# A change to a kernel

A Trainium2 kernel in raw Bass. Each change is traced through the code before it is run; then its result is given, and at the end why.

## The inputs

From the reference program:

~~~python
D_MODEL = 1024
BATCH = 1
SEQ = 512
DEPTH = 1
MIX_WIDTH = D_MODEL
ATT_WIDTH = MIX_WIDTH // 2
GMLP_WIDTH = MIX_WIDTH - ATT_WIDTH
ATT_HEAD_DIM = 64
N_ATT_HEADS = ATT_WIDTH // ATT_HEAD_DIM
N_GMLP_GROUPS = 8
GMLP_GROUP_DIM = GMLP_WIDTH // N_GMLP_GROUPS
CHUNK = 128
Q_BLOCK = 128
D_FF = 2816
CONV_WIDTH = 3
EPS = 1e-6
Q_END = ATT_WIDTH
K_END = 2 * ATT_WIDTH
V_END = 3 * ATT_WIDTH
U_END = V_END + GMLP_WIDTH
G_END = U_END + GMLP_WIDTH
IN_COLS = G_END + N_ATT_HEADS
CHUNK_2 = 64
LEFT_CHUNKS = 8
BAND = (LEFT_CHUNKS + 1) * CHUNK_2
MLA_HEADS = 8
MLA_Q_RANK = 256
MLA_KV_RANK = 128
MLA_NOPE = 64
MLA_ROPE = 32
MLA_QK = MLA_NOPE + MLA_ROPE
MLA_V = 64
ROPE_THETA = 10000.0
CA_HEADS = 8
CA_HEAD_DIM = 64
REL_CLIP = 128
D_MIX = MLA_HEADS * MLA_V + CA_HEADS * CA_HEAD_DIM
D_IN = MLA_Q_RANK + MLA_KV_RANK + MLA_ROPE + 3 * CA_HEADS * CA_HEAD_DIM
N_MOD = 6
NEG_INF = -1e30
_drawn_inputs = setup_inputs
def setup_inputs(seed=0):
    out = dict(first_inputs(seed))
    for name, value in second_inputs(seed + 1).items():
        if name != "x":
            out[name + "_2"] = value
    return out
def setup_inputs(seed=0):
    import zlib
    import numpy as np
    out = dict(_drawn_inputs(seed))
    spreads = {}
    factors = {'norm_mix_g': 3.442,
     'gmlp_norm_g': 8.0,
     'norm_ffn_g': 4.451,
     'conv_b': 8.0,
     'g_attn_norm_2': 6.946,
     'g_q_latent_2': 8.0,
     'g_kv_latent_2': 5.34,
     'g_mla_q_2': 8.0,
     'g_mla_k_2': 8.0,
     'g_ca_q_2': 8.0,
     'g_ca_k_2': 8.0,
     'conv_b_2': 17.98,
     'g_mlp_norm_2': 6.337}
    for name, (base, spread) in spreads.items():
        noise = np.random.default_rng([zlib.crc32(name.encode()), seed]).standard_normal(out[name].shape)
        drawn = base * np.exp(spread * noise) if base else spread * noise
        out[name] = __import__('jax').numpy.asarray(drawn.astype(out[name].dtype))
    for name, factor in factors.items():
        out[name] = (out[name] * factor).astype(out[name].dtype)
    return out
~~~

## The kernel

This version passes the check below. Parts that the changes do not touch are left out, as marked.

~~~python
from contextlib import ExitStack
import numpy as np
import concourse.bass as bass
from concourse import mybir
ALU = mybir.AluOpType
ACT = mybir.ActivationFunctionType
F32 = mybir.dt.float32
F32R = mybir.dt.float32r
BF16 = mybir.dt.bfloat16
I32 = mybir.dt.int32
AX_X = mybir.AxisListType.X
P = 128
D = 1024
T = 512
KD = D // P
TB = T // P
# ... lines 17 to 22 stand in the diff
EPS = 1e-6
MLA_QK = 96
ROPE = 32
ROPE_THETA = 10000.0
REL_CLIP = 128
CHUNK = 2048
# ... lines 29 to 36 left out
SMALL_PAD = 128
# ... lines 38 to 42 left out
BASE1 = {}
BASE2 = {}
at = 0
for name, count in STREAM1:
    BASE1[name] = at
# ... lines 48 to 50 left out
for name, count in STREAM2:
    BASE2[name] = at
    at += count
# ... lines 54 to 60 stand in the diff
n_cols = 0
for name, count in [
    ("mix_g", KD), ("ffn_g", KD), ("final_g", KD), ("attn2_g", KD), ("mlp2_g", KD), ("gmlp_g", 4),
# ... lines 64 to 69 left out
def build(nc, xT, cols_in, stream1, down1, stream2, down2, ada, c_row, w_spatial_T, b_spatial_rows, positions, rel_tiles, outT):
    ctx = ExitStack()
    with ctx:
        def sem(name):
            return ctx.enter_context(nc.semaphore(name))
        def sb(name, shape, dt=F32, scope=ctx):
            return scope.enter_context(nc.sbuf_tensor(name, shape, dt))
        psum = ctx.enter_context(nc.psum_tensor("psum", [P, 8, 512], F32))
        bank = [psum[:, b, :] for b in range(8)]
# ... lines 79 to 86 left out
        ones = sb("ones", [P, P])
        eps_c = sb("eps_c", [P, 1])
# ... lines 89 to 97 left out
        raw = [sb(f"raw{s}", [P, CHUNK]) for s in range(2)]
# ... lines 99 to 101 left out
        scratch = [sb(f"scratch{s}", [P, T]) for s in range(4)]
# ... lines 103 to 105 left out
        q_trig, k_trig, ang, turn = [trig_room[:, T * b:T * b + T] for b in range(4)]
# ... lines 107 to 109 left out
        def col_at(name, a, b):
            c = COLS[name][0]
            return cols[a:b, c:c + 1]
# ... lines 113 to 115 left out
        with ExitStack() as s:
            v1 = sb("v1", [P, TB, 512], F32, s)
            u_sb = sb("u_sb", [P, 4, T], F32, s)
            q1 = sb("q1", [P, PAIRS, T], F32, s)
            k1 = sb("k1", [P, PAIRS, T], F32, s)
# ... lines 121 to 127 left out
            csil = sb("csil", [P, D], F32, s)
# ... lines 129 to 142 left out
        with ExitStack() as s:
            qlh = sb("qlh", [P, 2, T], F32R, s)
            qll = sb("qll", [P, 2, T], F32R, s)
            kvh = sb("kvh", [P, T], F32R, s)
            kvl = sb("kvl", [P, T], F32R, s)
            k_rope = sb("k_rope", [P, T], F32, s)
            v2 = sb("v2", [P, TB, 512], F32, s)
            prob2 = [sb(f"prob2{b}", [P, 2, T], F32, s) for b in range(4)]
            probT2 = [sb(f"probT2{b}", [P, 2, T], F32, s) for b in range(2)]
            neg_max2 = sb("neg_max2", [P, 64], F32, s)
# ... lines 153 to 164 stand in the diff
                rel = sb("rel", [P, HEADS, T], F32, s2)
            with ExitStack() as s2:
                mq = sb("mq", [P, HEADS, T], F32, s2)
                mk = sb("mk", [P, HEADS, T], F32, s2)
# ... lines 169 to 171 left out
        lo_done = sem("lo_done")
# ... lines 173 to 179 left out
        setup1, setup2 = sem("setup1"), sem("setup2")
        c_landed, csil_done, csil_moved = sem("c_landed"), sem("csil_done"), sem("csil_moved")
        class Stage:
            pass
        def sems(stage, *names):
            return [sem(f"{stage}_{x}") for x in names]
# ... lines 186 to 188 left out
            s.sq, s.acc, s.ss, s.rstd, s.tmp, s.hi, s.lo = sems(name, "sq", "acc", "ss", "rstd", "tmp", "hi", "lo")
# ... lines 190 to 192 left out
            s.mm, s.h = sems(name, "mm", "h")
# ... lines 194 to 197 left out
            s.mm, s.base, s.tap, s.conv, s.silu, s.gated, s.hi, s.lo = sems(name, "mm", "base", "tap", "conv", "silu", "gated", "hi", "lo")
# ... lines 199 to 205 left out
        p1.mm, p1.act, p1.dve, p1.u, p1.q = sems("p1", "mm", "act", "dve", "u", "q")
        p2 = Stage()
        p2.mm, p2.dve = sems("p2", "mm", "dve")
        forget = Stage()
        forget.act, forget.dve = sems("forget", "act", "dve")
        decay = Stage()
        decay.hi, decay.dve, decay.head = sems("decay", "hi", "dve", "head")
        gate = Stage()
        gate.sq, gate.sum, gate.rstd, gate.done = sems("gate", "sq", "sum", "rstd", "done")
# ... lines 215 to 221 stand in the diff
        mix.hi, mix.lo = sems("mix", "hi", "lo")
        trig = Stage()
        trig.dve, trig.act, trig.row = sems("trig", "dve", "act", "row")
        weighted_acc = sem("weighted_acc")
        rope = Stage()
# ... lines 227 to 253 stand in the diff
        NEXT_BANK = bank[3]
        TURN_BANKS = psum[:, 4:6, :]
        HEADS_BANKS = bank[6:8]
# ... lines 257 to 262 left out
        def unit(a, step):
            return a * STEPS + step
# ... lines 265 to 276 left out
        c_raw = k1[:, 0:D // T, :].rearrange("p k t -> p (k t)")
# ... lines 278 to 284 left out
        def rstd(j):
# ... lines 286 to 288 left out
        def _(sp):
            def chunk(source, j, n, slot, width, first=False):
                if not first:
                    sp.wait_ge(lo_done, n - 1)
                sp.dma_start(raw[slot][:, 0:width], source[bass.ds(j * P, P), 0:width]).then_inc(landed[slot], 16)
# ... lines 294 to 331 left out
            stream(stream1, 0, BASE1["up"] + 2, KF - 2, ada_up)
            for b in range(2):
                ada_tile(N_ADA - 2 + b, b)
# ... lines 335 to 341 stand in the diff
            for m in range(KD):
                sp.wait_ge(res_down2.h, m + 1)
                sp.dma_start(outT[m * P:(m + 1) * P, :], h[:, m, :]).then_inc(out_done, 16)
            sp.wait_ge(out_done, 16 * KD)
        @block.gpsimd
        def _(pool):
# ... lines 348 to 350 left out
            def lows(a, b, w=CHUNK):
                with pool.Fori(0, (b - a) // 2) as i:
                    for s in range(2):
                        low(i * 2 + (a + s), (a + s) % 2, w)
# ... lines 355 to 363 stand in the diff
                        ins = pool.tensor_tensor(wl[slot][:, part], raw[slot][:, part], wh[slot][:, part].bitcast(F32), ALU.subtract)
                    ins.then_inc(lo_done, 1)
            pool.memset(ones[:, :], 1.0).then_inc(setup1, 1)
            pool.memset(eps_c[:, :], EPS).then_inc(setup1, 1)
# ... lines 368 to 380 left out
            for n in range(2):
                for x in range(4):
                    part = slice(w * x, w * x + w)
# ... lines 384 to 387 left out
                    ins = pool.tensor_tensor(wl[n][:, part], raw[n][:, part], wh[n][:, part].bitcast(F32), ALU.subtract)
# ... lines 389 to 399 left out
            for x in range(4):
                part = slice(w * x, w * x + w)
                if x == 0:
                    pool.wait_ge(hi_done, n + 1)
                ins = pool.tensor_tensor(wl[n % 2][:, part], raw[n % 2][:, part], wh[n % 2][:, part].bitcast(F32), ALU.subtract)
# ... lines 405 to 415 left out
            def constant(ins):
                nonlocal made
                made += 1
                ins.then_inc(setup2, 1)
# ... lines 420 to 427 stand in the diff
                constant(pool.affine_select(out=t[:, :], in_=t[:, :], compare_op=ALU.not_equal, fill=1.0, base=0,
                                   pattern=[[-1, P]], channel_multiplier=1))
            constant(pool.memset(ones64[0:64, 0:64], 1.0))
            constant(pool.memset(ones64[64:P, 64:P], 1.0))
# ... lines 432 to 439 left out
        def _(act):
            def high(n, slot, i16=None):
# ... lines 442 to 445 left out
                else:
                    act.wait_ge(landed[slot], i16 + 16 * (n // 2 + 1))
                    act.activation(wh[slot][:, 0:w], raw[slot][:, 0:w], ACT.Copy).then_inc(hi_done, 1)
            def split_next(n, used, value, i=None, per=2):
                if n + 2 >= N_CHUNKS:
                    return
# ... lines 452 to 458 stand in the diff
                ins = act.activation(wh[m % 2][:, w * x:w * x + w], raw[m % 2][:, w * x:w * x + w], ACT.Copy)
                if x == 3:
                    ins.then_inc(hi_done, 1)
# ... lines 462 to 467 left out
            def rsqrt(out, mean_of, width, eps, done, count, times=1):
                act.activation(out, mean_of, ACT.Ln, bias=eps[:, :], scale=float(times * times) / width).then_inc(done, 1)
                act.wait_ge(done, count + 1)
                act.activation(out, out, ACT.Exp, scale=-0.5).then_inc(done, 1)
# ... lines 472 to 489 left out
            def attend(a, prob, probT, neg_max, row_sum, col0, beside=None, before=None):
                def turned(step):
                    V, w = unit(a, step - TURN_LAG), width(step - TURN_LAG)
                    act.wait_ge(att.pt, V + 1)
                    if V >= 2:
                        act.wait_ge(att.pv, V - 1)
                    act.activation(probT[V % 2][:, :, 0:w], TURN_BANKS[:, :, 0:w], ACT.Copy).then_inc(att.ptc, 1)
                for step in range(STEPS + LAG):
                    turning = TURN_LAG <= step < STEPS + TURN_LAG
                    if before is not None:
                        before(step)
                    if turning and a:
                        turned(step)
                    if step < STEPS:
                        V, w = unit(a, step), width(step)
                        if V >= 4:
                            act.wait_ge(att.pt, V - 3)
                        for e in range(2):
                            c = col0 + 2 * step + e
# ... lines 509 to 514 stand in the diff
                        beside(step)
                    if turning and a == 0:
                        turned(step)
                    if step > TB + LAG - 1 and (step - LAG) % TB == 0:
                        heads_high(a, (step - LAG) // TB - 1)
                heads_high(a, PAIRS - 1)
# ... lines 521 to 552 left out
            def up(L, base):
                act.preload_act_table(ACT.Silu)
                def four_tiles(i, base, i_landed=None, first=False):
                    def start(r):
                        act.wait_ge(L.mm, i * 4 + (r + 1))
                        act.activation(scratch[r][:, :], bank[r][:, :], ACT.Identity, bias=col(L.b, i * 4 + r),
                                       scale=col(L.w, i * 12 + (3 * r + 2))).then_inc(L.base, 1)
# ... lines 560 to 702 left out
            def head_square(out, tile, mm):
                act.wait_ge(p2.mm, mm)
                act.activation(out, tile, ACT.Square).then_inc(head.sq, 1)
            def head_root(job, width, ss_bank, times=1):
                act.wait_ge(head.ss, job + 1)
                if job >= 4:
                    act.wait_ge(head.done, job - 3)
                r = scratch[job % 4]
                act.activation(r[:, :], ss_bank[:, :], ACT.Ln, bias=(eps_c if times == 1 else eps64_c)[:, :],
                               scale=float(times * times) / width).then_inc(head.root, 1)
                act.wait_ge(head.root, job + 1)
# ... lines 714 to 722 stand in the diff
            head_root(JOB_KV, P, bank[4])
            head_root(JOB_QL, 2 * P, bank[5])
            act.wait_ge(head.pre, 1)
            act.activation(kvh[:, :], scratch[0][:, :], ACT.Copy).then_inc(lat.hi, 1)
# ... lines 727 to 730 left out
            for p in range(PAIRS + 1):
                if p < PAIRS:
                    for which in range(2):
# ... lines 734 to 736 left out
                        head_square(sq2[which][:, :], bank[c_bank(p) + which][:, :], P2["qk"[which]][p])
                    split_next(base + 2 + p, p2.mm, P2["k"][p])
                if p:
                    for which in range(2):
# ... lines 741 to 767 stand in the diff
            residual_down(res_down2, None, BASE2["down"])
        @block.vector
        def _(dve):
            def ada_sum(a):
                dve.wait_ge(ada_landed[a % 2], 16 * (a // 2 + 1))
                if a == ADA_EARLY:
                    dve.wait_ge(csil_moved, 2)
                for e in range(2):
                    c = csil[:, T * e:T * e + T] if a < ADA_EARLY else CSIL_HALVES[e][:, :]
                    part = ada_raw[:, a % 2, T * e:T * e + T]
                    dve.tensor_tensor_reduce(part, part, c, 1.0, 0.0, ALU.mult, ALU.add, mod_sum[:, e, a:a + 1]).then_inc(ada_red, 1)
# ... lines 779 to 892 left out
                        four_tiles(i, ())
            def heads_low(a, p):
# ... lines 895 to 901 stand in the diff
                            before(step)
                        V, w, c = unit(a, step), width(step), col0 + 2 * step
                        if a == 0:
                            for e in range(2):
                                dve.wait_ge(att.qk, 2 * V + e + 1)
                                dve.tensor_reduce(neg_max[:, c + e:c + e + 1], scores_banks(a, V)[e][:, 0:w], AX_X, ALU.max, negate=True).then_inc(att.max, 1)
                        elif a == 1:
                            dve.wait_ge(att.pt, V - 3)
                            for e in range(2):
                                dve.wait_ge(att.qk, 2 * V + e + 1)
                                dve.tensor_tensor_reduce(prob[V % 4][:, e, 0:w], scores_banks(a, V)[e][:, 0:w], rel[:, 2 * (step // TB) + e, T - w:T],
                                                         -1.0, FAR, ALU.add, ALU.min, neg_max[:, c + e:c + e + 1]).then_inc(att.max, 1)
# ... lines 914 to 920 stand in the diff
                        v = step - NORM_LAG
                        V, w, c = unit(a, v), width(v), col0 + 2 * v
                        dve.wait_ge(att.exp, 2 * V + 2)
                        dve.reciprocal(row_sum[:, c:c + 2], row_sum[:, c:c + 2]).then_inc(att.rinv, 1)
                        dve.wait_ge(att.rinv, V + 1)
                        dve.tensor_scalar(prob[V % 4][:, 0, 0:w], prob[V % 4][:, 0, 0:w], row_sum[:, c:c + 1], None, ALU.mult).then_inc(att.norm, 1)
# ... lines 927 to 932 stand in the diff
                    dve.wait_ge(mix.hi, e0 + e + 1)
                    dve.tensor_tensor(xl[:, tile0 + e, :], source(e)[:, :], xh[:, tile0 + e, :].bitcast(F32), ALU.subtract).then_inc(mix.lo, 1)
# ... lines 935 to 978 left out
            dve.wait_ge(gate.rstd, 2)
            for t in range(TB):
                groups = vg[:, t, :].rearrange("p (g d) -> p g d", g=HEADS)
# ... lines 982 to 992 stand in the diff
                dve.tensor_scalar(v1[:, t, :], bank[t][:, :], mix_col[:, t:t + 1], None, ALU.mult).then_inc(p1.dve, 1)
            dve.wait_ge(small_landed, 32)
            for t in range(4):
# ... lines 996 to 999 left out
                dve.tensor_tensor(scratch[t][:, :], scratch[t][:, :], u_sb[:, t, :], ALU.mult).then_inc(mixing.done, 1)
            def queries(p):
                dve.wait_ge(p1.mm, P1["q"][p])
                dve.scalar_tensor_tensor(q1[:, p, :], (bank[0] if p == 0 else NEXT_BANK)[:, :], HD ** -0.5, mix_row[:, :], ALU.mult, ALU.mult).then_inc(p1.q, 1)
# ... lines 1004 to 1016 stand in the diff
                    queries(p)
                if p < PAIRS and step % TB == 3:
                    keys(p)
            def beside(step):
# ... lines 1021 to 1073 left out
            dve.wait_ge(trig.row, 2)
            dve.wait_ge(rope.sq, 2)
            dve.tensor_tensor(k_rope[64:P, :], bank[1][64:P, :], k_trig[64:P, :], ALU.mult).then_inc(rope.dve, 1)
# ... lines 1077 to 1082 stand in the diff
            r = head_rstd(JOB_KV)
            dve.scalar_tensor_tensor(r[:, :], bank[0][:, :], col("kvl_g"), r[:, :], ALU.mult, ALU.mult).then_inc(head.pre, 1)
            r = head_rstd(JOB_QL)
# ... lines 1086 to 1095 left out
            for p in range(PAIRS):
                for which, (out, g) in enumerate(((cq, "cq_g"), (ck, "ck_g"))):
                    r = head_rstd(job_c(p, which))
                    dve.scalar_tensor_tensor(out[:, p, :], bank[c_bank(p) + which][:, :], col(g), r[:, :], ALU.mult, ALU.mult).then_inc(head.done, 1)
# ... lines 1100 to 1128 stand in the diff
            up(up2, False)
            residual_down(res_down2, 5)
        @block.tensor
        def _(pe):
            def split_product(out, lhs, rhs, first, last):
                for n, (a, b) in enumerate(((0, 0), (0, 1), (1, 0))):
                    ins = pe.matmul(out, lhs[a], rhs[b], start=first and n == 0, stop=last and n == 2)
                return ins
            def weights(slot, a, b):
                return wh[slot][:, a:b], wl[slot][:, a:b]
# ... lines 1139 to 1171 left out
            def attend(a, ready, scores, bias, v, prob, probT, ident, beside=None):
# ... lines 1173 to 1220 left out
            def out_begins(base, a, step):
                if step < STEPS:
                    return
                if step == STEPS:
                    pe.wait_ge(lo_done, base + 1)
                    if a == 0:
                        pe.wait_ge(mix.lo, 4)
                    else:
                        pe.wait_ge(heads.lo, PAIRS * a)
                    pe.wait_ge(att.exp, 2 * unit(a, STEPS - 1))
                first_out(base, a, PAIRS + step - STEPS)
# ... lines 1232 to 1410 left out
            def beside(step):
# ... lines 1412 to 1420 left out
            def head_sum(job, out, ones_of, squares):
                pe.wait_ge(head.sq, N_SQ[job])
                for n, sq in enumerate(squares):
                    ins = pe.matmul(out[:, :], ones_of[:, :], sq[:, :], start=n == 0, stop=n == len(squares) - 1)
                ins.then_inc(head.ss, 1)
            def last_sums():
                norm_sum(norm_attn2, 1, weighted_acc, KD + 2)
                pe.wait_ge(norm_final.acc, KD + 2)
                pe.matmul(SS_FINAL[:, :], ones[:, :], ss_final[:, :], start=True, stop=True).then_inc(norm_final.ss, 1)
            pe.wait_ge(lo_done, base + 1)
            normed_pair(bank[0:2], base % 2, p2.mm, norm_attn2, last_sums)
# ... lines 1432 to 1438 stand in the diff
                        pe.wait_ge(lat.lo, 3)
                    else:
                        pe.wait_ge(head.root, job_c(p - 1, which) + 1)
# ... lines 1442 to 1467 left out
            def chunked_ready(step):
                if step == 0:
                    pe.wait_ge(head.root, job_c(PAIRS - 1, 1) + 1)
                if step == 1:
                    pe.wait_ge(head.done, 2 * PAIRS)
                    pe.wait_ge(p2.dve, TB)
# ... lines 1474 to 1527 stand in the diff
def pair_chunks(w):
    n = w.shape[1] // PAIR_COLS
    return w.reshape(KD, P, n, PAIR_COLS).transpose(2, 1, 0, 3).reshape(n * P, CHUNK)
# ... lines 1531 to 1537 left out
def pad_columns(w, n):
    return np.concatenate([w, np.zeros((w.shape[0], n - w.shape[1]), w.dtype)], 1)
# ... lines 1540 to 1542 left out
def kernel(**inputs):
# ... lines 1544 to 1551 left out
    qk = np.concatenate([np.concatenate([w[:, P * p:P * p + P], w[:, 512 + P * p:512 + P * p + P]], 1) for p in range(PAIRS)], 1)
# ... lines 1553 to 1557 left out
    kvr = np.concatenate([w[:, 256:384], x, x, xs, xs], 1)
    ca = w[:, 416:]
    cqk = np.concatenate([np.concatenate([ca[:, P * p:P * p + P], ca[:, 512 + P * p:512 + P * p + P]], 1) for p in range(PAIRS)], 1)
# ... lines 1561 to 1568 stand in the diff
    parts = {}
    def features(name, a):
        parts[name] = a.reshape(-1, P).T
# ... lines 1572 to 1600 left out
    sign = np.concatenate([-np.ones(half, f32), np.ones(half, f32)])
    scale = f32(MLA_QK ** -0.5)
# ... lines 1603 to 1629 left out
~~~

## The check

Each version is built for the chip and then run in the instruction-level simulator with its race detector on. The run must end, and the outputs must be finite and agree with the reference within bounds. A version can fail by a data race, a semaphore race, a deadlock, NaN or inf, wrong values, a read of memory that it has not written, or a refusal by the build. The simulator fills memory that was never written with NaN and refuses most reads of bytes that still belong to an earlier tile.

## Change 1, to the kernel above

~~~diff
--- before.py
+++ after.py
@@ -17,6 +17,7 @@
 HEADS = 8
 HD = 64
 PAIRS = HEADS // 2
+STEPS = PAIRS * TB
 FF = 2816
 KF = FF // P
 UP_TILES = 2 * KF
@@ -54,7 +55,7 @@
 BASE2["down"] = at
 N_CHUNKS = at + N_DOWN
 def chunk_width(n):
-    if n == BASE1["f"]:
+    if n in (BASE1["f"], BASE2["mkv"]):
         return CHUNK // 2
     return DOWN_CHUNK if n >= BASE2["down"] or BASE1["down"] <= n < BASE1["down"] + N_DOWN else CHUNK
 COLS = {}
@@ -153,12 +154,15 @@
             row_sum2 = sb("row_sum2", [P, 64], F32, s)
             ident2 = sb("ident2", [P, P], F32, s)
             ident_b2 = sb("ident_b2", [P, P], BF16, s)
-            ones96 = sb("ones96", [P, P], F32, s)
+            ones_r = sb("ones_r", [P, P], F32R, s)
             ones64 = sb("ones64", [P, P], F32, s)
             chunk_b = sb("chunk_b", [P, P], BF16, s)
-            sb("to_row2", [P, SMALL_PAD + 2 * P], F32, s)
+            rq = sb("rq", [P, 2 * STEPS], F32, s)
+            sb("to_row2", [P, SMALL_PAD + 2 * P - 2 * STEPS], F32, s)
             sq2 = [sb(f"sq2{b}", [P, T], F32, s) for b in range(2)]
             sqk = [sb(f"sqk{b}", [P, T], F32, s) for b in range(2)]
+            rope_sq = sb("rope_sq", [P, T], F32R, s)
+            v3 = sb("v3", [P, TB, 512], F32, s)
             with ExitStack() as s2:
                 cq = sb("cq", [P, PAIRS, T], F32, s2)
                 ck = sb("ck", [P, PAIRS, T], F32, s2)
@@ -215,7 +219,8 @@
         mixing = Stage()
         mixing.mm, mixing.bias, mixing.done = sems("mixing", "mm", "bias", "done")
         att = Stage()
-        att.qk, att.max, att.exp, att.rinv, att.norm, att.pt, att.ptc, att.pv = sems("att", "qk", "max", "exp", "rinv", "norm", "pt", "ptc", "pv")
+        att.qk, att.raw, att.max, att.exp, att.rinv, att.norm, att.pt, att.ptc, att.pv = sems(
+            "att", "qk", "raw", "max", "exp", "rinv", "norm", "pt", "ptc", "pv")
         heads = Stage()
         heads.hi, heads.lo = sems("heads", "hi", "lo")
         mix = Stage()
@@ -227,27 +232,31 @@
         rope.dve, rope.sq = sems("rope", "dve", "sq")
         head = Stage()
         head.sq, head.ss, head.root, head.rstd, head.pre, head.done = sems("head", "sq", "ss", "root", "rstd", "pre", "done")
+        mla = Stage()
+        mla.mm, mla.sqq, mla.sqk, mla.ssq, mla.ssk, mla.root, mla.rstd, mla.rq, mla.q, mla.k, mla.v = sems(
+            "mla", "mm", "sqq", "sqk", "ssq", "ssk", "root", "rstd", "rq", "q", "k", "v")
         lat = Stage()
         lat.hi, lat.lo = sems("lat", "hi", "lo")
         P1 = {"u": [1, 2, 8, 9], "vg0": 3, "vg": [4, 5, 6, 7], "f": 10, "v0": 11, "v": [12, 13, 14, 15],
               "q": [16, 18, 20, 22], "k": [17, 19, 21, 23]}
-        P2 = {"kv": 1, "rope": 2, "ql": [3, 4], "q": [5, 7, 9, 11], "k": [6, 8, 10, 12], "v0": 13, "v": [14, 15, 16, 17],
-              "mq": [18 + 2 * x for x in range(HEADS)], "mk": [19 + 2 * x for x in range(HEADS)], "mv": [34, 35, 36, 37]}
+        P2 = {"kv": 1, "rope": 2, "ql": [3, 4], "q": [5, 7, 9, 11], "k": [6, 8, 10, 12], "v0": 13, "v": [14, 15, 16, 17]}
+        MLA = {name: n + 1 for n, name in enumerate(
+            ("k0", "q0", "q1", "k1", "q2", "q3", "k2", "q4", "q5", "v0", "k3", "v1", "v2", "v3", "q6", "q7"))}
+        MLA_BANKS = {"k0": bank[2], "q0": bank[3], "q1": bank[0], "k1": bank[1], "q2": bank[4], "q3": bank[5], "k2": bank[3], "q4": bank[0],
+                     "q5": bank[4], "v0": bank[2], "k3": bank[5], "v1": bank[1], "v2": bank[0], "v3": bank[4], "q6": bank[6], "q7": bank[4]}
         V2_BANKS = bank[4:6] + bank[0:2]
-        MV_BANKS = bank[4:6] + bank[2:4]
         JOB_KV, JOB_QL = 0, 1
         def job_c(p, which):
             return 2 + 2 * p + which
-        def job_m(hd, which):
-            return 2 + 2 * PAIRS + 2 * hd + which
         N_SQ = {}
-        for x in range(2 + 2 * PAIRS + 2 * HEADS):
+        for x in range(2 + 2 * PAIRS):
             N_SQ[x] = x + 1 + (x >= JOB_QL)
         def c_bank(p):
             return (6, 4, 0)[p % 3]
-        def m_bank(hd):
-            return (2, 0, 4)[hd % 3]
-        STEPS = PAIRS * TB
+        KEY_SUMS = bank[6]
+        QUERY_SUMS = bank[7]
+        square_q = sq2 + scratch[2:4]
+        EARLY = HEADS // 2
         NORM_LAG = 1
         TURN_LAG = 3
         LAG = 4
@@ -335,7 +344,7 @@
             stream(down1, BASE1["down"], 0, N_DOWN)
             base = N1 + N_DOWN
             for j in range(BASE2["out"] - base):
-                chunk(stream2, j, base + j, (base + j) % 2, CHUNK)
+                chunk(stream2, j, base + j, (base + j) % 2, chunk_width(base + j))
             stream(stream2, base, BASE2["out"] - base, KD // 2)
             stream(stream2, base, BASE2["up"] - base, KF)
             stream(down2, BASE2["down"], 0, N_DOWN)
@@ -355,9 +364,8 @@
                 if (b - a) % 2:
                     low(b - 1, (b - 1) % 2, w)
             def low_quarters(a, b):
-                w = CHUNK // 4
                 for n in range(a, b):
-                    slot = n % 2
+                    slot, w = n % 2, chunk_width(n) // 4
                     pool.wait_ge(hi_done, n + 1)
                     for x in range(4):
                         part = slice(w * x, w * x + w)
@@ -420,8 +428,7 @@
                 pool.wait_ge(setup2, made)
             constant(pool.memset(ident2[:, :], 0.0))
             constant(pool.memset(ident_b2[:, :], 0.0))
-            constant(pool.memset(ones96[0:96, :], 1.0))
-            constant(pool.memset(ones96[96:P, :], 0.0))
+            constant(pool.tensor_copy(ones_r[:, :], ones[:, :]))
             constant(pool.memset(ones64[:, :], 0.0))
             constant(pool.memset(chunk_b[:, :], 0.0))
             for t in (ident2, ident_b2):
@@ -452,7 +459,7 @@
                 act.wait_ge(used, value)
                 high(n + 2, n % 2, None if i is None else i * (16 * per // 2))
             def split_quarter(n, x, used, value):
-                m, w = n + 2, CHUNK // 4
+                m, w = n + 2, chunk_width(n + 2) // 4
                 if x == 0:
                     act.wait_ge(used, value)
                     act.wait_ge(landed[m % 2], 16 * (m // 2 + 1))
@@ -509,6 +516,8 @@
                             act.wait_ge(att.max, 2 * V + e + 1)
                             out = prob[V % 4][:, e, 0:w]
                             source, sign = (out, -1.0) if a == 1 else (scores_banks(a, V)[e][:, 0:w], 1.0)
+                            if a == 2:
+                                sign = rq[:, 2 * step + e:2 * step + e + 1]
                             act.activation(out, source, ACT.Exp, bias=neg_max[:, c:c + 1],
                                            scale=sign, accum_out=row_sum[:, c:c + 1]).then_inc(att.exp, 1)
                     if beside is not None:
@@ -714,9 +723,10 @@
                 act.activation(r[:, :], r[:, :], ACT.Exp, scale=-0.5).then_inc(head.rstd, 1)
             split_next(base, p2.mm, P2["rope"])
             head_square(sq2[0][:, :], bank[0][:, :], P2["kv"])
-            for b in range(2):
-                act.activation(sqk[b][64:P, :], bank[1][64:P, :], ACT.Square).then_inc(rope.sq, 1)
+            act.activation(sqk[0][64:96, :], bank[1][64:96, :], ACT.Square).then_inc(rope.sq, 1)
             split_next(base + 1, p2.mm, P2["ql"][1])
+            act.wait_ge(rope.sq, 1)
+            act.activation(rope_sq[64:96, :], sqk[0][64:96, :], ACT.Copy).then_inc(rope.sq, 1)
             head_square(sq2[1][:, :], bank[2][:, :], P2["ql"][0])
             act.wait_ge(norm_attn2.lo, 2 * KD)
             head_square(scratch[3][:, :], bank[3][:, :], P2["ql"][1])
@@ -741,27 +751,65 @@
                         x = job_c(p - 1, which)
                         head_root(x, HD, SS_BANKS[which], 1 if which else 8)
             split_next(base + 6, p2.mm, P2["v0"])
-            def next_chunk(step):
+            def square_head(hd):
+                act.wait_ge(mla.mm, MLA[f"q{hd}"])
+                if hd >= 4:
+                    act.wait_ge(mla.ssq, hd - 3)
+                act.activation(square_q[hd % 4][0:96, :], MLA_BANKS[f"q{hd}"][0:96, :], ACT.Square).then_inc(mla.sqq, 1)
+            def square_keys(p):
+                act.wait_ge(mla.mm, MLA[f"k{p}"])
+                if p >= 2:
+                    act.wait_ge(mla.ssk, p - 1)
+                act.activation(sqk[p % 2][:, :], MLA_BANKS[f"k{p}"][:, :], ACT.Square).then_inc(mla.sqk, 1)
+            def root_keys(p):
+                act.wait_ge(mla.ssk, p + 1)
+                if p >= 2:
+                    act.wait_ge(mla.k, p - 1)
+                r = scratch[p % 2]
+                act.activation(r[:, :], KEY_SUMS[:, :], ACT.Ln, bias=eps_c[:, :], scale=1.0 / MLA_QK).then_inc(mla.root, 1)
+                act.wait_ge(mla.root, p + 1)
+                act.activation(r[:, :], r[:, :], ACT.Exp, scale=-0.5).then_inc(mla.rstd, 1)
+            def root_heads(hd0, hd1):
+                part = slice(TB * hd0, TB * hd1)
+                act.wait_ge(mla.ssq, hd1)
+                rsqrt(rq[:, part], QUERY_SUMS[:, part], MLA_QK, eps_c, mla.rq, 0 if hd0 == 0 else 2)
+            def values(t):
+                act.wait_ge(mla.mm, MLA[f"v{t}"])
+                act.activation(v3[:, t, :], MLA_BANKS[f"v{t}"][:, :], ACT.Copy).then_inc(mla.v, 1)
+            def chunk_and_squares(step):
                 if 2 <= step < 6:
                     split_quarter(base + 7, step - 2, p2.mm, P2["v"][TB - 1])
-            attend(1, prob2, probT2, neg_max2, row_sum2, 0, next_chunk)
-            for hd in range(HEADS + 1):
-                if hd < HEADS:
-                    for which in range(2):
-                        x = job_m(hd, which)
-                        act.wait_ge(head.ss, x - 3 if hd else x - which)
-                        if which == 0:
-                            head_square(sq2[hd % 2][:, :], bank[m_bank(hd)][:, :], P2["mq"][hd])
-                        else:
-                            head_square(sqk[hd % 2][0:64, :], bank[m_bank(hd) + 1][0:64, :], P2["mk"][hd])
-                if hd:
-                    for which in range(2):
-                        head_root(job_m(hd - 1, which), MLA_QK, bank[6 + which])
-            def next_chunks(step):
-                if 2 <= step < 10:
-                    n, x = (step - 2) // 4, (step - 2) % 4
-                    split_quarter(base + 8 + n, x, p2.mm, (P2["mq"][HEADS - 1], P2["mv"][TB - 1])[n])
-            attend(2, prob2, probT2, neg_max2, row_sum2, 2 * STEPS, next_chunks)
+                if step == STEPS + 1:
+                    square_keys(0)
+                    square_head(0)
+                if step == STEPS + 2:
+                    square_head(1)
+                    square_keys(1)
+            attend(1, prob2, probT2, neg_max2, row_sum2, 0, chunk_and_squares)
+            square_head(2)
+            root_keys(0)
+            square_head(3)
+            square_keys(2)
+            square_head(4)
+            root_keys(1)
+            square_head(5)
+            root_heads(0, EARLY)
+            values(0)
+            square_keys(3)
+            root_keys(2)
+            values(1)
+            root_keys(3)
+            values(2)
+            values(3)
+            def heads_and_chunks(step):
+                if step < 2:
+                    square_head(6 + step)
+                if step == 3:
+                    root_heads(EARLY, HEADS)
+                if 4 <= step < 12:
+                    n, x = (step - 4) // 4, (step - 4) % 4
+                    split_quarter(base + 8 + n, x, mla.mm, (MLA["q7"], MLA["v3"])[n])
+            attend(2, prob2, probT2, neg_max2, row_sum2, 2 * STEPS, heads_and_chunks)
             residual_out(res_out2, norm_mlp2, BASE2["out"])
             norm_high(norm_mlp2, eps_c, 3, after_out(res_out2, norm_mlp2, BASE2["out"]))
             up(up2, BASE2["up"])
@@ -895,7 +943,7 @@
                 high, low = head_tiles(a, p)
                 dve.wait_ge(heads.hi, PAIRS * a + p + 1)
                 dve.tensor_tensor(low, HEADS_BANKS[p % 2][:, :], high.bitcast(F32), ALU.subtract).then_inc(heads.lo, 1)
-            def attend(a, prob, neg_max, row_sum, col0, before=None, beside=None):
+            def attend(a, prob, neg_max, row_sum, col0, before=None, beside=None, after=None):
                 for step in range(STEPS + LAG):
                     if step < STEPS:
                         if before is not None:
@@ -914,7 +962,9 @@
                         else:
                             b = (2, 0)[V % 2]
                             dve.wait_ge(att.qk, 2 * V + 2)
-                            dve.tensor_reduce(neg_max[:, c:c + 2], psum[:, b:b + 2, 0:w], AX_X, ALU.max, negate=True).then_inc(att.max, 2)
+                            dve.tensor_reduce(neg_max[:, c:c + 2], psum[:, b:b + 2, 0:w], AX_X, ALU.max, negate=True).then_inc(att.raw, 1)
+                            dve.wait_ge(att.raw, step + 1)
+                            dve.tensor_tensor(neg_max[:, c:c + 2], neg_max[:, c:c + 2], rq[:, 2 * step:2 * step + 2], ALU.mult).then_inc(att.max, 2)
                         if beside is not None:
                             beside(step)
                     if NORM_LAG <= step < STEPS + NORM_LAG:
@@ -927,6 +977,8 @@
                         dve.tensor_scalar(prob[V % 4][:, 1, 0:w], prob[V % 4][:, 1, 0:w], row_sum[:, c + 1:c + 2], None, ALU.mult).then_inc(att.norm, 1)
                     if step > TB + LAG and (step - LAG - 1) % TB == 0:
                         heads_low(a, (step - LAG - 1) // TB - 1)
+                    if after is not None and step >= STEPS:
+                        after(step)
                 heads_low(a, PAIRS - 1)
             def mix_low(e0, count, tile0, source):
                 for e in range(count):
@@ -982,11 +1034,6 @@
                 dve.tensor_tensor(groups, groups,
                                   vrs[:, HEADS * t:HEADS * t + HEADS].rearrange("p (g c) -> p g c", c=1).broadcast_to([P, HEADS, HD]),
                                   ALU.mult).then_inc(gate.done, 1)
-            dve.wait_ge(csil_done, 3)
-            dve.tensor_tensor(csil[:, :], csil[:, :], c_raw, ALU.mult).then_inc(csil_done, 1)
-            dve.wait_ge(csil_done, 4)
-            ada_sum(0)
-            ada_sum(1)
             dve.wait_ge(norm_mix.rstd, 4)
             for t in range(TB):
                 dve.wait_ge(p1.mm, P1["v"][t])
@@ -1004,13 +1051,18 @@
             def keys(p):
                 dve.wait_ge(p1.mm, P1["k"][p])
                 dve.tensor_tensor(k1[:, p, :], (bank[1] if p == 0 else NEXT_BANK)[:, :], mix_row[:, :], ALU.mult).then_inc(p1.dve, 1)
-            queries(0)
-            keys(0)
             def decay_head(hd):
                 if hd < HEADS:
                     dve.tensor_scalar(dec_k[hd % 4][:, :], dec_all[:, :], col("head_row", hd), None, ALU.mult).then_inc(decay.head, 1)
+            queries(0)
             decay_head(0)
             decay_head(1)
+            dve.wait_ge(csil_done, 3)
+            dve.tensor_tensor(csil[:, :], csil[:, :], c_raw, ALU.mult).then_inc(csil_done, 1)
+            dve.wait_ge(csil_done, 4)
+            ada_sum(0)
+            ada_sum(1)
+            keys(0)
             def next_keys(step):
                 p = step // TB + 1
                 if p < PAIRS and step % TB == 1:
@@ -1077,6 +1129,9 @@
             dve.tensor_tensor(turn[64:P, :], bank[1][0:64, :], k_trig[0:64, :], ALU.mult).then_inc(rope.dve, 1)
             dve.wait_ge(rope.dve, 2)
             dve.tensor_tensor(k_rope[64:P, :], k_rope[64:P, :], turn[64:P, :], ALU.add).then_inc(rope.dve, 1)
+            dve.tensor_tensor(rope_sq[96:P, :], sqk[0][64:96, :], rope_sq[64:96, :].bitcast(F32), ALU.subtract).then_inc(rope.dve, 1)
+            dve.wait_ge(rope.dve, 3)
+            dve.tensor_copy(k_rope[0:64, :], k_rope[64:P, :]).then_inc(rope.dve, 1)
             def head_rstd(job):
                 dve.wait_ge(head.rstd, job + 1)
                 return scratch[job % 4]
@@ -1100,29 +1155,46 @@
             for t in range(TB):
                 dve.wait_ge(p2.mm, P2["v"][t])
                 dve.tensor_copy(v2[:, t, :], V2_BANKS[t][:, :]).then_inc(p2.dve, 1)
-            dve.wait_ge(setup2, 12)
+            dve.wait_ge(setup2, 11)
             dve.wait_ge(rel_landed[0], 32)
             def rest_of_rel(step):
                 if step == TB:
                     dve.wait_ge(rel_landed[1], 32)
-            attend(1, prob2, neg_max2, row_sum2, 0, rest_of_rel)
-            def mla_values(t):
-                dve.wait_ge(p2.mm, P2["mv"][t])
-                dve.tensor_copy(v2[:, t, :], MV_BANKS[t][:, :]).then_inc(p2.dve, 1)
-            for hd in range(HEADS):
-                if hd == HEADS - 1:
-                    for t in range(TB):
-                        mla_values(t)
-                tile = bank[m_bank(hd)]
-                r = head_rstd(job_m(hd, 0))
-                dve.tensor_tensor(mq[:, hd, :], tile[:, :], q_trig, ALU.mult).then_inc(head.pre, 1)
-                dve.wait_ge(head.pre, 4 + 2 * hd)
-                dve.tensor_tensor(mq[:, hd, :], mq[:, hd, :], r[:, :], ALU.mult).then_inc(head.done, 1)
-                tile = bank[m_bank(hd) + 1]
-                r = head_rstd(job_m(hd, 1))
-                dve.scalar_tensor_tensor(mk[0:64, hd, :], tile[0:64, :], col_at("mk_g", 0, 64), r[0:64, :], ALU.mult, ALU.mult).then_inc(head.pre, 1)
-                dve.tensor_tensor(mk[64:P, hd, :], k_rope[64:P, :], r[64:P, :], ALU.mult).then_inc(head.done, 1)
-            attend(2, prob2, neg_max2, row_sum2, 2 * STEPS)
+            def query_head(hd):
+                dve.wait_ge(mla.sqq, hd + 1)
+                dve.tensor_tensor(mq[:, hd, :], MLA_BANKS[f"q{hd}"][:, :], q_trig, ALU.mult).then_inc(mla.q, 1)
+            def key_heads(p):
+                dve.wait_ge(mla.rstd, p + 1)
+                r, tile = scratch[p % 2], MLA_BANKS[f"k{p}"]
+                for e in range(2):
+                    a, b = HD * e, HD * e + HD
+                    dve.scalar_tensor_tensor(mk[0:64, 2 * p + e, :], tile[a:b, :], col_at("mk_g", a, b), r[a:b, :], ALU.mult, ALU.mult)
+                for e in range(2):
+                    a, b = HD * e, HD * e + HD
+                    ins = dve.tensor_tensor(mk[64:P, 2 * p + e, :], k_rope[a:b, :], r[a:b, :], ALU.mult)
+                ins.then_inc(mla.k, 1)
+            def first_heads(step):
+                if step in (STEPS + 1, STEPS + 2):
+                    query_head(step - STEPS - 1)
+            attend(1, prob2, neg_max2, row_sum2, 0, rest_of_rel, None, first_heads)
+            query_head(2)
+            query_head(3)
+            key_heads(0)
+            query_head(4)
+            key_heads(1)
+            query_head(5)
+            key_heads(2)
+            def heads_known(step):
+                if step == 0:
+                    dve.wait_ge(mla.rq, 2)
+                if step == 2 * TB:
+                    dve.wait_ge(mla.rq, 4)
+            def last_heads(step):
+                if step == 0:
+                    key_heads(3)
+                if step in (1, 2):
+                    query_head(5 + step)
+            attend(2, prob2, neg_max2, row_sum2, 2 * STEPS, heads_known, last_heads)
             dve.wait_ge(norm_final.tmp, KD)
             residual_out(res_out2, norm_mlp2, 2, False)
             norm_tiles(norm_mlp2, lambda k: modA[:, 1, k:k + 1], lambda k: mod[:, 3, k:k + 1], lambda: piece(res_out2, norm_mlp2, 2, 3))
@@ -1432,7 +1504,7 @@
             pe.wait_ge(lo_done, base + 2)
             for e in range(2):
                 features_tile(bank[2 + e], (base + 1) % 2, e).then_inc(p2.mm, 1)
-            pe.wait_ge(setup2, 11)
+            pe.wait_ge(setup2, 10)
             def pair_sums(p):
                 for which in range(2):
                     if p == 0:
@@ -1474,54 +1546,100 @@
             def chunked(p, i, e, out, w):
                 return pe.matmul(out[:, 0:w], cq[rows(e), p, P * i:P * i + P], ck[rows(e), p, 0:w], start=True, stop=True)
             nq, nk = BASE2["mq"], BASE2["mkv"]
-            def mla_head(hd):
-                if hd == 0:
-                    pe.wait_ge(lo_done, nk + 1)
-                    pe.wait_ge(att.exp, 2 * unit(1, STEPS - 1))
-                if hd == 1:
-                    pe.wait_ge(att.exp, 2 * unit(1, STEPS))
-                if hd >= 3:
-                    pe.wait_ge(head.done, 2 * PAIRS + 2 * (hd - 2))
+            def queries(hd):
                 for k in range(2):
                     a = 1024 * k + P * hd
-                    ins = split_product(bank[m_bank(hd)][:, :], weights(nq % 2, a, a + P), (qlh[:, k, :], qll[:, k, :]), k == 0, k == 1)
-                ins.then_inc(p2.mm, 1)
-                split_product(bank[m_bank(hd) + 1][:, :], weights(nk % 2, P * hd, P * hd + P), (kvh[:, :], kvl[:, :]), True, True).then_inc(p2.mm, 1)
+                    ins = split_product(MLA_BANKS[f"q{hd}"][:, :], weights(nq % 2, a, a + P), (qlh[:, k, :], qll[:, k, :]), k == 0, k == 1)
+                ins.then_inc(mla.mm, 1)
+            def keys(p):
+                split_product(MLA_BANKS[f"k{p}"][:, :], weights(nk % 2, P * p, P * p + P), (kvh[:, :], kvl[:, :]), True, True).then_inc(mla.mm, 1)
+            def values(t):
+                split_product(MLA_BANKS[f"v{t}"][:, :], (kvh[:, P * t:P * t + P], kvl[:, P * t:P * t + P]), weights(nk % 2, 512, 1024),
+                              True, True).then_inc(mla.mm, 1)
+            def query_sums(hd):
+                pe.wait_ge(mla.sqq, hd + 1)
+                for i in range(TB):
+                    c = 2 * (TB * (hd // 2) + i) + hd % 2
+                    ins = pe.matmul(QUERY_SUMS[:, c:c + 1], square_q[hd % 4][0:96, P * i:P * i + P], ones[0:96, 0:1], start=True, stop=True)
+                ins.then_inc(mla.ssq, 1)
+            def key_sums(p):
+                pe.wait_ge(mla.sqk, p + 1)
+                if p:
+                    pe.wait_ge(mla.root, p)
+                pe.matmul(KEY_SUMS[:, :], ones_r[64:P, :], rope_sq[64:P, :], start=True, stop=False)
+                pe.matmul(KEY_SUMS[:, :], ones64[:, :], sqk[p % 2][:, :], start=False, stop=True).then_inc(mla.ssk, 1)
             def first_heads(step):
-                if step in (STEPS + 1, STEPS + 2):
-                    mla_head(step - STEPS - 1)
+                if step == STEPS + 1:
+                    pe.wait_ge(lo_done, nk + 1)
+                    pe.wait_ge(att.max, 2 * unit(1, STEPS - 1))
+                    keys(0)
+                    queries(0)
+                if step == STEPS + 2:
+                    pe.wait_ge(att.max, 2 * unit(1, STEPS))
+                    queries(1)
+                    keys(1)
             attend(1, chunked_ready, chunked, None, v2, prob2, probT2, ident2, first_heads)
-            def mla_values(t):
-                pe.wait_ge(head.done, 2 * PAIRS + 2 * (6 + t // 2))
-                split_product(MV_BANKS[t][:, :], (kvh[:, P * t:P * t + P], kvl[:, P * t:P * t + P]), weights(nk % 2, 1024, 1536),
-                              True, True).then_inc(p2.mm, 1)
-            for hd in range(1, HEADS + 1):
-                if 2 <= hd < HEADS:
-                    mla_head(hd)
-                if hd == HEADS:
-                    mla_values(0)
-                    mla_values(1)
-                for which in range(2):
-                    x = job_m(hd - 1, which)
-                    if hd == 1:
-                        pe.wait_ge(heads.lo, 2 * PAIRS)
-                    if hd >= 2:
-                        pe.wait_ge(head.root, x - 1)
-                    head_sum(x, bank[6 + which], ones96, [(sq2, sqk)[which][(hd - 1) % 2]])
-            mla_values(2)
-            mla_values(3)
+            queries(2)
+            pe.wait_ge(heads.lo, PAIRS + 3)
+            key_sums(0)
+            queries(3)
+            pe.wait_ge(heads.lo, 2 * PAIRS)
+            query_sums(0)
+            pe.wait_ge(mla.q, 1)
+            keys(2)
+            query_sums(1)
+            pe.wait_ge(mla.q, 2)
+            queries(4)
+            key_sums(1)
+            query_sums(2)
+            pe.wait_ge(mla.q, 3)
+            queries(5)
+            query_sums(3)
+            pe.wait_ge(mla.k, 1)
+            values(0)
+            pe.wait_ge(mla.q, 4)
+            keys(3)
+            key_sums(2)
+            pe.wait_ge(mla.k, 2)
+            values(1)
+            pe.wait_ge(mla.rq, 1)
+            query_sums(4)
+            query_sums(5)
+            key_sums(3)
+            pe.wait_ge(mla.q, 5)
+            values(2)
+            pe.wait_ge(mla.q, 6)
+            values(3)
             def latent_ready(step):
                 if step == 0:
-                    pe.wait_ge(p2.dve, 2 * TB)
+                    pe.wait_ge(mla.v, 1)
+                    pe.wait_ge(mla.k, 3)
                 if step == 1:
-                    pe.wait_ge(head.done, 2 * PAIRS + 2 * HEADS)
-                    pe.wait_ge(head.root, job_m(HEADS - 1, 1) + 1)
+                    pe.wait_ge(mla.v, 3)
+                if step % TB == 0 and step >= 2 * TB:
+                    pe.wait_ge(mla.q, 2 * (step // TB) + 2)
+                    pe.wait_ge(mla.k, step // TB + 1)
             def latent(p, i, e, out, w):
                 hd = 2 * p + e
                 pe.matmul(out[:, 0:w], mq[:, hd, P * i:P * i + P], mk[:, hd, 0:w], start=True, stop=False)
             def chunk_mask(p, i, e, out, w):
                 return pe.matmul(out[:, w - P:w], ident_b2[:, :], chunk_b[:, :], start=False, stop=True)
-            attend(2, latent_ready, latent, chunk_mask, v2, prob2, probT2, ident2, lambda step: out_begins(BASE2["out"], 2, step))
+            def last_heads(step):
+                if step == 0:
+                    pe.wait_ge(mla.root, 4)
+                    queries(6)
+                if step == 1:
+                    pe.wait_ge(mla.v, 4)
+                    queries(7)
+                if step in (2, 3):
+                    query_sums(4 + step)
+                if step == TURN_LAG:
+                    pe.wait_ge(mla.q, 8)
+                    pe.wait_ge(mla.k, 4)
+                if step == LAG + TB:
+                    pe.wait_ge(mla.rq, 3)
+                out_begins(BASE2["out"], 2, step)
+            attend(2, latent_ready, latent, chunk_mask, v3, prob2, probT2, ident2, last_heads)
             residual_out(res_out2, norm_mlp2, BASE2["out"], 2)
             up(up2, norm_mlp2, BASE2["up"])
             residual_down(up2, res_down2, BASE2["down"], None)
@@ -1561,8 +1679,7 @@
     wq = f["w_q_up_2"][0].reshape(2 * P, HEADS, MLA_QK)
     wq = np.concatenate([wq, wq[:, :, 80:96], wq[:, :, 64:80]], 2).reshape(2, P, HEADS * P)
     wkv = f["w_kv_up_2"][0].reshape(P, HEADS, P)
-    wk = np.concatenate([wkv[:, :, :HD], np.zeros((P, HEADS, HD), f32)], 2).reshape(P, HEADS * P)
-    mkv = pad_columns(np.concatenate([wk, wkv[:, :, HD:].reshape(P, 512)], 1), CHUNK)
+    mkv = pad_columns(np.concatenate([wkv[:, :, :HD].reshape(P, 512), wkv[:, :, HD:].reshape(P, 512)], 1), CHUNK)
     stream2 = np.concatenate([
         pair_chunks(kvr), pair_chunks(w[:, :256]), pair_chunks(cqk), wide_chunks(ca[:, 1024:]),
         wq.transpose(1, 0, 2).reshape(P, CHUNK), mkv, pair_chunks(f["w_out_2"][0]), up_chunks(f["w_up_2"][0], 0, 1)])
~~~

### Trace

1. The diff in order.
 - Constants: `STEPS` moves up (16); `chunk_width` gives `mkv` 1024.
 - Tiles: `ones96` becomes F32R `ones_r`; `rq` (32 columns) comes out of `to_row2`; `rope_sq` (2 KiB) and `v3` (8 KiB) are new, ahead of `cq`.
 - Semaphores: `att.raw` and the `mla` stage; tables `MLA` and `MLA_BANKS`.
 - sync and gpsimd: chunk widths; one setup constant fewer.
 - scalar: rope square split in two, new squares, roots and values, `rq` as the Exp scale.
 - vector: max times `rq`, an `after` hook, csil block moved, `rope_sq` low half, `k_rope` copied down, new head functions.
 - tensor: rewritten MLA section.
 - host: `mkv` packed as 512 key and 512 value columns.

2. Space. Growth is 10 KiB in the second scope; `rq` plus the shortened `to_row2` keep 384 columns. The total cannot be formed, because other tiles are left out. `cq`, `ck` and `rel` shift by 10 KiB relative to first-scope tiles; the waits guarding those loads are in left-out lines.

3. Setup count. Two `ones96` memsets become one `tensor_copy`, so 12→11 and 11→10 agree. The copy reads `ones`, set by the same Pool engine; Pool's own wait on `setup1` after that memset is in left-out lines. Matmuls reading `ones` also precede this phase.

4. Rope squares. ACT does Square into `sqk[0][64:96]` (rope.sq 1), waits 1, then Copy to `rope_sq[64:96]` (2). DVE has `wait_ge(rope.sq, 2)` before its first use, then subtracts into `rope_sq[96:P]`; both SBUF inputs start at 64, one quadrant. Increments 1, 2, 3 (add), 4 (subtract): `wait_ge(rope.dve, 3)` covers the add before `k_rope[0:64, :]` is copied. Rows 64:96 hold `xs`, a permutation of `x`, so the square sum holds.

5. Key sums. `ones_r[64:P]` times high plus low gives the 32 rope squares to every row; `ones64` adds each head's 64 rows. One start, one stop, bank 6. F32R operands are written as F32R by Pool, ACT and DVE. Bank 6 held pairs 0 and 2 of attention 1: `heads.lo >= PAIRS + 3` = 7 covers pair 2. PE reads DVE's half after that later DVE increment. Closed.

6. Query sums. Column `2*(TB*(hd//2)+i)+hd%2` equals `2*step+e`. Heads 0..3 fill 0..15, matching `root_heads(0, 4)`. Each one-column matmul uses start=True with no open accumulation, so clearing bits in bank 7 loses nothing. `query_sums(4)` waits `mla.rq` 1, the Ln that reads bank 7; `heads.lo` 8 covers its earlier use.

7. Score maths. `mq` now lacks the root; Exp takes scale `rq` and bias `-max*rq`. `rq` is positive, so the maximum is still right and the mask stays hugely negative. DVE waits `mla.rq` 2 at step 0 and 4 at step 8, and `att.raw >= step+1` before the in-place multiply. ACT's Exp follows `att.max`. Closed.

8. PE numbering. Program order is k0 q0 q1 k1 q2 q3 k2 q4 q5 v0 k3 v1 v2 v3 q6 q7, the tuple exactly.

9. Bank reuse.
 - k0/q0 in banks 2, 3 at `att.max` 62: V=30 is read by DVE, while ACT reads only `prob` for a == 1. q1/k1 in banks 0, 1 at 64.
 - q2/q3 in banks 4, 5: the last PV must consume `probT`, hence after the ACT copy.
 - k2 in 3 after q0 (q 1); q4 in 0 after q1 (q 2); q5 in 4 after q2 (q 3); v0 in 2 after k0 (k 1); k3 in 5 after q3 (q 4); v1 in 1 after k1 (k 2); v2 in 0 after q4 (q 5); v3 in 4 after q5 (q 6).
 - q6 in 6 after `mla.root` 4; q7 in 4 after `mla.v` 4.
 DVE queries wait `sqq`, so ACT's square has left the bank. Scores of attention 2: step 0 (banks 2, 3) waits v 1 and k 3; step 1 (0, 1) waits v 3. Turning at step 3 waits q 8 and k 4; bank 7 heads at step 8 wait `rq` 3. The place of `beside` within PE's step is left out.

10. Does the middle deadlock? ACT: square 2 (mm 5), root_keys 0 (ssk 1), square 3, keys 2, square 4 (ssq 1), root 1 (ssk 2), square 5, root_heads (ssq 4), v0, keys 3, root 2 (k 1), v1, root 3 (k 2), v2, v3. PE gives ssk 1 before q3, ssq 1 before k2, ssk 2 after q4, ssq 4 after q5. DVE gives q 3 and q 4 from sqq 3 and 4, then k 1 from rstd 1, q 5, k 2, q 6, k 3. No entry needs a later one.

11. Does attention 2 deadlock? ACT squares 6 and 7 at steps 0 and 1 need PE's q6 and q7 of those steps; PE sums at 2 and 3; DVE queries 6 and 7 at 1 and 2; PE's q 8 at step 3 is met. ACT's `root_heads(4, 8)` at step 3 needs ssq 8 from PE step 3, whose sqq 8 came at ACT step 1. At the end of attention 1, ACT turns before `beside`, so step 17 gets `att.pt` from PE step 17 without needing DVE's hook. Closed.

12. Buffers. `square_q[2:4]` is scratch 2, 3 and `root_keys` uses 0, 1: disjoint. `sqk[p%2]` is rewritten after `ssk` p-1; heads 4..7 after ssq hd-3. `mq` overlays `cq`/`ck` and is first written at DVE step 17, after `att.qk` for every score. `mk` overlays `rel`, last read by DVE itself ahead of `att.max`; ACT waits for that before its Exps, and DVE has waited for their `att.exp` before it writes `mk`. The two unsignalled `mk` writes precede the signalled one on DVE.

13. `col_at("mk_g", 64, 128)` is newly read for odd heads; its host rows are left out. The printed scale for that gain is one factor, 8.0, with empty spreads. Nothing printed shows a bad row.

14. Weights. `mkv` chunk is base+9; `split_quarter(base + 7)` writes width 256 quarters, and Pool uses the same. Keys read 0:512, values 512:1024, as packed. Refills wait MLA q7 = 16 and v3 = 14, the last users of each slot.

15. csil move. `c_raw` is `k1[:, 0:2]`; the multiply still precedes `keys(0)`, which overwrites it. `decay_head` reads `dec_all` after the q wait, one wait earlier than before; its producer is unprinted.

16. Forecast: the handoffs close, so a pass is expected. The riskiest access is q7 into turning bank 4, closed by `pe.wait_ge(mla.v, 4)` and `pe.wait_ge(mla.q, 8)`. What remains is the unprinted `mk_g` rows and shifted aliases.

Verdict before the run: it passes the check (chance of passing: 72 in 100).

### Result

The version passed the check. It also gave the right result on a Trainium2 chip.

## Why change 1 passed

A near version failed with a data race:

~~~text
PsumBankConflict: PSUM bank conflict (core 0): Activation READ(psum) and the earlier DVE READ(psum) both use PSUM bank 3, partitions 0-31, and nothing orders them: the earlier instruction is DVE instruction #774 and engine Activation is only synchronized with DVE instructions through #769.
Prior Instruction I-3317 : DVE TensorTensor wait:S[mla_mm]>=2 out=[dt.float32@mq_set:[[4096, 128], [1, 512]]] in=[dt.float32@psum_set+1536:[[4096, 128], [1, 512]], dt.float32@ada_raw_set:[[2048, 128], [1, 512]]] op=AluOpType.mult  update:S[mla_q]++1
[cut]
~~~

From that version to this one:

~~~diff
--- before.py
+++ after.py
@@ -1162,5 +1162,5 @@
                     dve.wait_ge(rel_landed[1], 32)
             def query_head(hd):
-                dve.wait_ge(mla.mm, MLA[f"q{hd}"])
+                dve.wait_ge(mla.sqq, hd + 1)
                 dve.tensor_tensor(mq[:, hd, :], MLA_BANKS[f"q{hd}"][:, :], q_trig, ALU.mult).then_inc(mla.q, 1)
             def key_heads(p):
~~~

The easiest place to break is the pair of readers on each fresh query tile. `MLA_BANKS["q0"]` is bank 3. Scalar squares its rows 0:96 in `square_head`, and Vector multiplies the whole tile by `q_trig` in `query_head`. Both need PE's increment of `mla.mm` to 2, and neither needs the other's data, so a wait for the matmul alone leaves two engines free to read one bank together.

The version that passes closes this in `query_head` with `dve.wait_ge(mla.sqq, hd + 1)`. `mla.sqq` is raised by the completed Square, so Vector reads only after Scalar has left the bank. The same wait also carries the matmul, since `square_head` waited on `mla.mm` first.

The near version had `dve.wait_ge(mla.mm, MLA[f"q{hd}"])` there. Its message shows that wait, `S[mla_mm]>=2`, on a Vector TensorTensor reading `psum_set+1536`; 1536 / 512 = 3. It reports that Activation's read of bank 3 and this read have nothing ordering them. The Activation instruction is not printed; it is likely Square 0.

The rule is in the message and in the Trainium skill's PSUM page: two engines may not use one bank and quadrant at once, reads against reads included. The page reports a hardware error and wrong data for such overlaps; no chip run of the near version is given.

The trace in hindsight. The forecast was right. Step 9 decided it: "DVE queries wait `sqq`, so ACT's square has left the bank" is the line whose loss breaks the near version. Step 16 ranked another access, q7 in bank 4, as riskiest; that access is closed as stated, but the near run shows the query tile to be the fragile one.

Two steps miscount, without touching the forecast. Step 12 speaks of two unsignalled `mk` writes, but `key_heads` makes four writes and only the last carries `mla.k`, so three are unsignalled; they still precede the signalled one on Vector. Step 15 has `decay_head` one wait earlier than before, but it now also runs ahead of the two `csil_done` waits and the `ada_landed` waits of `ada_sum`, which used to come before it. Recounted: `att.max` 62 covers V=0..30, columns 0..15 hold heads 0..3, and q7 is 16 and v3 is 14 in `MLA`.

Left-out lines carried the place of `beside` in PE's step (9, 11), the `mk_g` rows (13), the producer of `dec_all` (15) and the shifted aliases (2). The pass, with a right result on the chip, settles these for this version.

To carry over. When a change gives one PSUM tile two readers on different engines, check that one reader waits on the other's completion and not only on the matmul, because two reads of one bank and quadrant conflict as well.
